# A change to a kernel

A Trainium2 kernel in raw Bass. Each change is traced through the code before it is run; then its result is given, and at the end why.

## The inputs

From the reference program:

~~~python
D_MODEL = 1024
BATCH = 1
SEQ = 512
DEPTH = 2
CHUNK = 64
RMS_EPS = 1e-6
DN_WIDTH = D_MODEL // 2
DN_DHEAD = 128
DN_HEADS = DN_WIDTH // DN_DHEAD
DN_CONV = 4
SA_WIDTH = D_MODEL // 4
SA_DHEAD = 64
SA_HEADS = SA_WIDTH // SA_DHEAD
SA_DKV = SA_DHEAD
IDX_HEADS = 4
IDX_DHEAD = 64
IDX_TOPK_MAX = 256
Q_BLOCK = 128
HG_WIDTH = D_MODEL // 4
HG_DHEAD = 64
HG_HEADS = HG_WIDTH // HG_DHEAD
D_MIX = DN_WIDTH + SA_WIDTH + HG_WIDTH
D_FF = 2816
FFN_CONV = 3
SPLIT_SIZES = (DN_WIDTH, DN_WIDTH, DN_WIDTH, DN_WIDTH, DN_HEADS, DN_HEADS,
               SA_WIDTH, SA_DKV, SA_DKV, IDX_HEADS * IDX_DHEAD, IDX_DHEAD, IDX_HEADS,
               HG_WIDTH, HG_WIDTH, HG_WIDTH, HG_WIDTH)
D_IN = sum(SPLIT_SIZES)
SPLIT_POINTS = tuple(int(p) for p in np.cumsum(SPLIT_SIZES)[:-1])
HEAD_DIM = 64
LRU_WIDTH = D_MODEL // 2
LRU_BLOCKS = LRU_WIDTH // HEAD_DIM
SB_HEADS = D_MODEL // 256
FOX_HEADS = D_MODEL // 256
SB_WIDTH = SB_HEADS * HEAD_DIM
CONV_WIDTH = 4
LRU_C = 8.0
def setup_inputs(seed=0):
    out = dict(first_inputs(seed))
    for name, value in second_inputs(seed + 1).items():
        if name != "x":
            out[name + "_2"] = value
    return out
def setup_inputs(seed=0):
    import zlib
    import numpy as np
    out = dict(_drawn_inputs(seed))
    spreads = {}
    factors = {'hg_lb': 7.337,
     'hg_norm': 2.996,
     'b_fgate_2': 34.216,
     'conv_b_2': 2.889,
     'b_rgate_2': 57.214,
     'b_igate_2': 32.888,
     'g_qk_2': 3.513}
    for name, (base, spread) in spreads.items():
        noise = np.random.default_rng([zlib.crc32(name.encode()), seed]).standard_normal(out[name].shape)
        drawn = base * np.exp(spread * noise) if base else spread * noise
        out[name] = __import__('jax').numpy.asarray(drawn.astype(out[name].dtype))
    for name, factor in factors.items():
        out[name] = (out[name] * factor).astype(out[name].dtype)
    return out
~~~

## The kernel

This version passes the check below. Parts that the changes do not touch are left out, as marked.

~~~python
from contextlib import ExitStack
import math
import numpy as np
import concourse.bass as bass
from concourse import mybir
ALU = mybir.AluOpType
ACT = mybir.ActivationFunctionType
F32 = mybir.dt.float32
FR = mybir.dt.float32r
U32 = mybir.dt.uint32
AX = mybir.AxisListType.X
ENGINES = ("pe", "act", "dve", "pool", "sp")
# ... lines 13 to 40 left out
class Window:
# ... lines 42 to 49 left out
    def add(self, a, b, active):
# ... lines 51 to 57 left out
        self.mode, self.loaded, self.moving, self.ends, self.last, self.floor = None, {}, {}, {}, 0.0, floor
# ... lines 59 to 90 left out
        self.sem, self.by, self.load, self.rests, self.n = None, 0, None, False, None
    def then_inc(self, sem, n):
        if n:
            value = self.queue.program.value
            value[sem] = value.get(sem, 0) + n
            self.sem, self.by = sem, n
            return sem, value[sem]
class Queue:
    def __init__(self, program, lane, eng):
        self.program, self.eng, self.sem, self.waits = program, eng, f"{lane}_{eng}", []
    def wait_ge(self, *pairs):
        self.waits += flat(list(pairs))
    def put(self, issue, cost, tables=None):
        s = Step(self, issue, self.waits, cost, tables)
        s.section = self.program.section
        self.waits = []
        self.program.steps.append(s)
        return s
# ... lines 109 to 112 left out
    def matmul(self, out, lhsT, rhs, **kw):
        records, n, m = 1 if lhsT.dtype == FR else 2, width(rhs), width(lhsT)
        s = self.put(lambda e: e.matmul(out, lhsT, rhs, **kw), records * max(records * n, 2 * m) / 2.4)
        s.tile, s.records, s.size = tile_of(lhsT, out), records, n
        s.out, s.stop = out, kw["stop"]
        return s
# ... lines 119 to 123 left out
    def activation(self, out, x, func, **kw):
        tables = (kw.pop("table"),) if "table" in kw else TABLES.get(func)
        kw = {k: v for k, v in kw.items() if v is not None}
        cost = 60 + 0.88 * width(out) + 90 * ("scale" in kw and not isinstance(kw["scale"], float))
        return self.put(lambda e: e.activation(out, x, func, **kw), cost, tables)
    def tensor_tensor(self, out, a, b, op):
        return self.vector(lambda e: e.tensor_tensor(out, a, b, op), width(out))
    def scalar_tensor_tensor(self, out, a, scalar, b, op0, op1, **kw):
        return self.vector(lambda e: e.scalar_tensor_tensor(out, a, scalar, b, op0, op1, **kw), width(out), 185.0 if kw else 125.0)
    def tensor_scalar(self, out, a, s1, s2, op0, *op1):
        return self.vector(lambda e: e.tensor_scalar(out, a, s1, s2, op0, *op1), width(out), 110.0, 0.8)
# ... lines 135 to 146 left out
    def copy_predicated(self, out, mask, data):
        return self.vector(lambda e: e.copy_predicated(out, mask, data), width(out))
# ... lines 149 to 158 left out
        self.pe, self.act, self.dve, self.pool, self.sp = (Queue(program, name, e) for e in ENGINES)
# ... lines 160 to 175 left out
def graph(steps):
    value, made, last = {}, {}, {}
# ... lines 178 to 182 left out
        last[s.queue] = s
# ... lines 184 to 282 left out
        for sem, value in s.waits:
# ... lines 284 to 287 left out
        for sem, value in need.items():
# ... lines 289 to 295 left out
        self.ap, self.sem, self.free, self.full = ap, sem, [], None
# ... lines 297 to 347 left out
P = 128
S = 512
# ... lines 350 to 357 left out
NEG = -1.0e30
# ... lines 359 to 373 left out
NCONST = _columns(CONST, [("ident", 128), ("ones", 128), ("blk64", 128), ("lt", 128), ("strict", 64), ("tri", 64),
                          ("eye", 64), ("nm1", 64), ("nm1t", 64), ("mb", 160), ("hm", 384), ("half", 2), ("reset", 512)])
CONST2 = {}
NCONST2 = _columns(CONST2, [("past", 128), ("ntri", 128), ("nones", 128), ("later", 128), ("sel", 4)])
def constants():
    i = np.arange(128)
    r, c = i[:, None], i[None, :]
    same = (r // 64) == (c // 64)
    r6, c6 = r % 64, np.arange(64)[None, :]
    a = np.zeros((128, NCONST), np.float32)
    def put(name, m, k=0):
        a[:, CONST[name] + k:CONST[name] + k + m.shape[1]] = m
    put("ident", r == c)
# ... lines 387 to 397 stand in the diff
    for n, b in enumerate((1, 2, 4, 8, 16, 32)):
        put("hm", (r6 // (2 * b) == c6 // (2 * b)) & (c6 // b % 2 == 1) & (r6 // b % 2 == 0), 64 * n)
    put("half", np.concatenate([r < 64, r >= 64], 1))
    put("reset", np.tile(c6 > 0, (128, 8)))
    b2 = np.zeros((128, NCONST2), np.float32)
    def put2(name, m, k=0):
        b2[:, CONST2[name] + k:CONST2[name] + k + m.shape[1]] = m
    put2("past", r < c)
    put2("ntri", -1.0 * (r >= c))
    put2("nones", -np.ones((128, 128)))
    put2("later", NEG * (c > r))
    put2("sel", -1.0 * ((r == np.arange(4)) | (r == 32 + np.arange(4))))
    return a, b2
HALVES = (slice(0, 256), slice(256, 512))
class Memory:
    def __init__(self, nc, ctx, A):
# ... lines 414 to 426 left out
        self.spinner = self.program.spinner = self.ones = self.place("spinner", [P, P], FR)
        self.program.zeros = self.place("zeros", [P, 32], FR)
        self.same64 = self.place("same64", [P, P], FR)
# ... lines 430 to 432 left out
        for i in range(4):
            t = Slot(self.place(f"tmp{i}", [P, S]))
            t.fr = self.place(f"tmp{i}r", [P, S], FR, self.top - 4 * S)
# ... lines 436 to 440 left out
        self.hh = self.place("hh", [P, NT, S], FR)
        self.hl = self.place("hl", [P, NT, S], FR)
# ... lines 443 to 445 left out
        for i, w in enumerate(self.parts.slots):
            w.hi, w.lo = self.place(f"wh{i}", [P, 1024], FR), self.place(f"wl{i}", [P, 1024], FR)
        at = self.top
        self.ah = self.place("ah", [P, NF, S], FR, at)
        self.al = self.place("al", [P, NF, S], FR, at + NF * S * 4)
        self.gv = Turn([Slot(self.place(f"gv{i}", [P, S], F32, at + 2 * NF * S * 4 + 2048 * i)) for i in range(4)] + [self.acc])
        self.mod_sum = Slot(self.place("mod_sum", [P, S], F32, 229344 - 2048))
        self.high = Slot(self.place("high", [P, S], FR, 229344 - 4096))
        layout1(self, at)
        layout2(self, at)
        self.banks = [Slot(ctx.enter_context(nc.psum_tensor(f"bank{i}", [P, S], F32))) for i in range(8)]
# ... lines 457 to 467 left out
    def place(self, name, shape, dtype=F32, at=None):
        n = (4 * int(np.prod(shape[1:])) + 31) // 32 * 32
        if at is None:
            at = self.top
            self.top += n
        assert at + n <= 229344, (name, at, n)
        return self.nc.alloc_sbuf_tensor_at(name, shape, dtype, offset=at)
    def k(self, name, n=128, i=0):
        at = CONST[name] + i
        return self.con[:, at:at + n]
    def k2(self, name, n=128, i=0):
# ... lines 479 to 486 left out
def chunk(mem, src, cols, parts=None):
    q, r, w = mem.weights, mem.raw.next(), parts or mem.parts.next()
    n = width(src)
    q.sp.wait_ge(r.free)
    landed = q.sp.dma_start(r.ap[:, 0:n], src.rearrange("p k m -> p (k m)")).then_inc(r.sem, 16)
    q.act.wait_ge(landed, w.free)
    w.hi_ready = q.act.activation(w.hi[:, 0:n], r.ap[:, 0:n], ACT.Copy).then_inc(q.act.sem, 1)
    q.dve.wait_ge(w.hi_ready)
    w.lo_ready = q.dve.tensor_tensor(w.lo[:, 0:n], r.ap[:, 0:n], w.hi[:, 0:n].bitcast(F32), ALU.subtract).then_inc(q.dve.sem, 1)
    r.free = [w.lo_ready]
    w.h = w.hi[:, 0:n].rearrange("p (k m) -> p k m", m=cols)
    w.l = w.lo[:, 0:n].rearrange("p (k m) -> p k m", m=cols)
# ... lines 499 to 516 left out
def product(mem, dram, cols, xh, xl, x_ready, bank, chunks=(8,), modulate=False):
# ... lines 518 to 522 left out
        w.free = [done]
# ... lines 524 to 531 left out
        w.free = [w.done]
# ... lines 533 to 540 left out
        w.free = [w.done]
# ... lines 542 to 548 left out
        t.free = [half.free for half in t.half]
# ... lines 550 to 556 left out
        t.free = [squared]
# ... lines 558 to 565 left out
        b.done = q.pe.matmul(b.ap[:, j:j + 1], t.ap[:, P * n:P * n + P], mem.k("ones", 1), start=start and n == 0, stop=stop and j == blocks[-1]).then_inc(q.pe.sem, 1)
    t.free = [b.done]
# ... lines 568 to 576 left out
    b.free = [mean]
# ... lines 578 to 590 left out
    stat.free, to.free, to.laid = [laid], [], laid
# ... lines 592 to 599 left out
    b.free = [s.then_inc(q.pe.sem, 1)]
# ... lines 601 to 606 left out
def normed(mem, gain, shift=None, mod_ready=None):
    used = []
    for i in range(NT):
        mem.h_ready[i] = [None, None]
    for h, c in enumerate(HALVES):
# ... lines 612 to 618 left out
        def parts(i):
            t = ts[i]
            q.act.wait_ge(t.full)
            if shift is None:
                hi = q.act.activation(mem.hh[:, i, c], t.ap[:, :], ACT.Copy).then_inc(q.act.sem, 1)
                q.dve.wait_ge(hi)
                lo = q.dve.tensor_tensor(mem.hl[:, i, c], t.ap[:, :], mem.hh[:, i, c].bitcast(F32), ALU.subtract).then_inc(q.dve.sem, 1)
            else:
                hi = q.act.activation(mem.hh[:, i, c], t.ap[:, :], ACT.Identity, bias=shift(i)).then_inc(q.act.sem, 1)
                q.dve.wait_ge(hi)
                lo = q.dve.scalar_tensor_tensor(mem.hl[:, i, c], t.ap[:, :], shift(i), mem.hh[:, i, c].bitcast(F32), ALU.add, ALU.subtract).then_inc(q.dve.sem, 1)
# ... lines 630 to 634 left out
def post_norm(mem, m, m_ready, gain):
    old = [list(r) for r in mem.x_ready]
    for h, c in enumerate(HALVES):
# ... lines 638 to 643 left out
        def add(i):
# ... lines 645 to 650 left out
        mem.r[h] = half_rstd(mem, h, mem.banks[5])
def start(mem):
    q, A, eps = mem.norm, mem.A, mem.eps
    mem.eps_set = []
# ... lines 655 to 658 left out
    mem.spinner_set = q.act.activation(mem.spinner[:, :], mem.acc.ap[:, 0:P], ACT.Copy).then_inc(q.act.sem, 1)
    mem.acc.free = [mem.spinner_set]
    mem.spinner_set = [mem.spinner_set, q.pool.memset(mem.program.zeros[:, :].bitcast(F32), 0.0).then_inc(q.pool.sem, 1)]
    preload_ln(mem)
    w = mem.weights
    mem.x_ready = [[None, None] for _ in range(NT)]
# ... lines 665 to 673 left out
    mem.small_in = w.sp.dma_start(mem.small[:, :], A["small"]).then_inc("small_in", 16)
    split(mem)
    for h, c in enumerate(HALVES):
        q, acc, tmp, b, blocks = mem.halves[h], mem.acc.half[h], Turn([t.half[h] for t in mem.tmps]), mem.banks[7], (2 * h, 2 * h + 1)
# ... lines 678 to 681 left out
        mem.r[h] = half_rstd(mem, h, b)
# ... lines 683 to 685 left out
    mem.con1_in = mem.weights.sp.dma_start(mem.con[:, 384:], mem.A["con"][:, 384:]).then_inc("con1_in", 16)
    q.act.wait_ge(mem.small_in, mem.h_ready[NT - 1])
    mem.c_ready = q.act.activation(mem.cact[:, :], mem.small[:, 2 * (W1 + W2):2 * (W1 + W2) + 8], ACT.Silu).then_inc(q.act.sem, 1)
# ... lines 689 to 712 left out
    mem.bounds = [[t[:, 16:18], t[:, 18:20], t[:, 20:22]], [t[:, 2:4], t[:, 4:6], t[:, 6:8]]]
    mem.bounds_ready = [rest, minus, least, first]
def up_geglu(mem, l):
    q, bank = mem.ffn, Turn(mem.banks[:5])
    first = together(mem, [mem.A["up1"][l, n] for n in range(3)], mem.banks[0:3])
    for f in range(NF):
# ... lines 719 to 740 left out
        hi = q.act.activation(mem.ah[:, f, :], g.ap[:, :], ACT.Copy).then_inc(q.act.sem, 1)
        q.dve.wait_ge(hi)
        lo = q.dve.tensor_tensor(mem.al[:, f, :], g.ap[:, :], mem.ah[:, f, :].bitcast(F32), ALU.subtract).then_inc(q.dve.sem, 1)
        g.free, v.free = [lo], [s]
        mem.a_ready[f] = [hi, lo]
def up_swiglu(mem, l, j):
    q, bank = mem.ffn, Turn(mem.banks[:5])
    first = together(mem, [mem.A["up2"][l, j, n] for n in range(3)], mem.banks[0:3])
    for f in range(NF):
# ... lines 750 to 754 left out
        g.free = [s]
        q.dve.wait_ge(s, done[1])
        s = q.dve.tensor_tensor(t.ap[:, :], u.ap[:, :], t.ap[:, :], ALU.mult).then_inc(q.dve.sem, 1)
        u.free = [s]
        q.act.wait_ge(s)
        hi = q.act.activation(mem.ah[:, f, :], t.ap[:, :], ACT.Copy).then_inc(q.act.sem, 1)
        q.dve.wait_ge(hi)
        lo = q.dve.tensor_tensor(mem.al[:, f, :], t.ap[:, :], mem.ah[:, f, :].bitcast(F32), ALU.subtract).then_inc(q.dve.sem, 1)
        t.free = [lo]
        mem.a_ready[f] = [hi, lo]
def down(mem, dram, xh, xl, x_ready, chunks, take, halved=1, spare=None, norm=True):
# ... lines 766 to 774 left out
    for h, c in enumerate(HALVES):
        blocks, sums = (2 * h, 2 * h + 1), mem.banks[7]
# ... lines 777 to 799 left out
        b.free = [s]
        m_ready[i] = [s, s] if h is None else [s, None] if h == 0 else [m_ready[i][0], s]
    return take
def add_x(mem, gain, mod_ready, last=False):
# ... lines 804 to 808 left out
        b.free = [s]
# ... lines 810 to 830 left out
        b.free = [done[-1]]
    mem.crow_ready, mem.crow_used = done, []
def modulation_steps(mem):
    q = mem.modulate
    for l in range(DEPTH):
# ... lines 836 to 848 left out
        for j in range(3):
            gain, sc, gt = (mem.dmod[:, l, 2 * j, :], mem.mod[:, l, 24 * j + 8:24 * j + 16],
# ... lines 851 to 894 left out
        w.free = [done]
def transposes(mem, q, b, blocks, wait):
    for n, x in enumerate(blocks):
        q.pe.wait_ge(wait, b.free)
        s = q.pe.transpose(b.ap[0:width(x), P * n:P * n + x.shape[0]], x, mem.k("ident")).then_inc(q.pe.sem, 1 if n == len(blocks) - 1 else 0)
    return s
def sum_squares(mem, q, y, y_ready, ones, b, t):
# ... lines 902 to 905 left out
    hi = q.act.activation(high.ap[:, :], y, ACT.Square).then_inc(q.act.sem, 1)
    q.pool.wait_ge(squared, hi)
    lo = q.pool.tensor_tensor(t.fr[:, :], t.ap[:, :], high.ap[:, :].bitcast(F32), ALU.subtract).then_inc(q.pool.sem, 1)
    q.pe.wait_ge(hi, b.free, mem.spinner_set, mem.same64_set)
    m = q.pe.matmul(b.ap[:, :], ones[:, :], high.ap[:, :], start=True, stop=False).then_inc(q.pe.sem, 1)
    high.free = [m, lo]
    q.pe.wait_ge(lo)
    return q.pe.matmul(b.ap[:, :], ones[:, :], t.fr[:, :], start=False, stop=True).then_inc(q.pe.sem, 1)
def head_rstd(mem, q, y, y_ready, ones, n, b, t):
    summed = sum_squares(mem, q, y, y_ready, ones, b, t)
    q.act.wait_ge(summed)
    log = q.act.activation(t.ap[:, :], b.ap[:, :], ACT.Ln, bias=mem.eps[:, 0:1], scale=1.0 / n, table="natural_log").then_inc(q.act.sem, 1)
    b.free, t.free = [log], []
    q.act.wait_ge(log)
    return q.act.activation(t.ap[:, :], t.ap[:, :], ACT.Exp, scale=-0.5).then_inc(q.act.sem, 1)
def to_mix(mem, q, i, y, y_ready, gain, r, r_ready, t, times=None, times_ready=None):
# ... lines 922 to 928 left out
    hi = q.act.activation(mem.hh[:, i, :], t.ap[:, :], ACT.Copy).then_inc(q.act.sem, 1)
    q.dve.wait_ge(hi)
    lo = q.dve.tensor_tensor(mem.hl[:, i, :], t.ap[:, :], mem.hh[:, i, :].bitcast(F32), ALU.subtract).then_inc(q.dve.sem, 1)
    t.free = [lo]
    mem.mix_ready[i] = [hi, lo]
def run(mem):
    A = mem.A
    mem.modulation = modulation_steps(mem)
    mem.out_done = []
    start(mem)
    for l in range(DEPTH):
        mem.program.section = "first", l
        mixer1(mem, l)
        mem.program.section = None
# ... lines 943 to 967 left out
def finish(mem):
    q = mem.output
    q.sp.wait_ge(mem.out_done)
    q.sp.end()
def layout1(mem, at):
    def put(name, shape, dtype=F32):
        nonlocal at
        t = mem.place(name, shape, dtype, at)
        at += (4 * int(np.prod(shape[1:])) + 31) // 32 * 32
        return t
    first = at
    mem.pairs = []
    for p in range(2):
# ... lines 981 to 989 left out
        v.qk = put(f"dqk{p}", [P, 8, 64])
        v.s = Turn([Slot(put(f"ds{p}{i}", [P, 2, P])) for i in range(2)])
        v.u = Turn([Slot(put(f"du{p}{i}", [P, 2, P])) for i in range(2)])
        if p == 0:
            mem.sz = mem.place("sz", [P, 4, S], F32, k_at)
        mem.pairs.append(v)
# ... lines 996 to 1002 stand in the diff
        w.hi, w.lo = (mem.place(f"w{n}1{i}", [P, 1024], FR, b_at + 8192 * i + 4096 * (n == "l")) for n in "hl")
    mem.av = mem.place("av", [P, 5, 64], F32, at)
    at += 1024
    mem.gs = put("gs", [P, 308])
    mem.qi, mem.ki = put("qi", [P, 4, S]), put("ki", [P, S])
    mem.ysa = mem.qi.rearrange("p (t x) s -> p t x s", x=2)[:, :, 0, :]
    mem.score = [put("b0", [P, P])] + [put(f"score{i}", [P, P * (i + 1)]) for i in range(1, 4)]
    mem.logit = [Slot(put(f"logit{i}", [P, S])) for i in range(2)]
    mem.apt = Slot(put("apt", [P, S]))
    mem.ast = [Slot(put(f"ast{i}", [P, 8])) for i in range(6)]
    mem.hq, mem.hk, mem.hb, mem.hg = (mem.place(n, [P, 2, S], F32, 16512 + 4096 * i) for i, n in enumerate(("hq", "hk", "hb", "hg")))
    mem.hi = put("hi", [P, 4, 256])
    mem.he, mem.ht = mem.acc, Turn([mem.mod_sum, Slot(put("ht", [P, S]))])
    mem.ha, mem.hkd = Slot(put("ha", [P, 8, 64])), Slot(put("hkd", [P, 4, P]))
    mem.hs = Slot(put("hs", [P, 64, 7]))
    mem.hgl = put("hgl", [P, 2, 8])
    assert at <= 229344 - 4096, at
    mem.m_mix = mem.place("m_mix", [P, NT, S], F32, first)
def mixer1(mem, l):
    A, B, tmps = mem.A, mem.banks, mem.tmps
    before = list(mem.x_ready)
    mem.high.free, mem.mod_sum.free = list(mem.crow_used), list(mem.crow_used)
    x_free = normed(mem, lambda i: mem.p1(l, "mix_pre", i))
    parked = [None] * NT
    if l:
        for i in range(NT):
            q = mem.output
            q.sp.wait_ge(mem.x_ready[i])
            parked[i] = q.sp.dma_start(A["out"][:, i, :], mem.x[:, i, :]).then_inc(f"park{i}", 16)
    x_free += parked
    mem.padded = []
    q = mem.lane("padding")
    q.pool.wait_ge(before)
    mem.padded.append(q.pool.memset(mem.qi[:, :, :], 0.0).then_inc(q.pool.sem, 1))
    for v in mem.pairs:
        for u in v.u.slots:
            q.pool.wait_ge(before)
# ... lines 1040 to 1052 left out
        projections.append(done)
        return b, done
    def spread(x, n):
        return x.unsqueeze(2).to_broadcast([x.shape[0], x.shape[1], n])
    def rep(m, n):
        return m.unsqueeze(1).to_broadcast([m.shape[0], n, m.shape[1]])
# ... lines 1059 to 1065 stand in the diff
    def gates():
        q, t = mem.lane("gates"), tmps[0]
        b, done = project(21)
        q.dve.wait_ge(done)
        k1 = q.dve.tensor_copy(mem.ki[0:64, :], b.ap[0:64, :]).then_inc(q.dve.sem, 1)
        q.dve.wait_ge(done)
        k2 = q.dve.tensor_copy(mem.ki[64:128, :], b.ap[0:64, :]).then_inc(q.dve.sem, 1)
        q.dve.wait_ge(done, t.free)
        rows = q.dve.tensor_copy(t.ap[:, :], b.ap[:, :]).then_inc(q.dve.sem, 1)
        b.free = [k1, k2, rows]
        b = B[2]
        turned = transposes(mem, q, b, [t.ap[:, P * j:P * j + P] for j in range(4)], rows)
        t.free = [turned]
        bj = b.ap[:, :].rearrange("p (j x) -> p j x", j=4)[:, :, 64:128]
        dt = rep(mem.p1(l, "dt", 0, 4), 4)
        q.dve.wait_ge(turned)
        wi = q.dve.tensor_scalar(g4["wi"], bj[:, :, 0:4], 0.0625, None, ALU.mult).then_inc(q.dve.sem, 1)
        q.dve.wait_ge(turned, mem.small_in)
        x = q.dve.tensor_tensor(g4["x"], bj[:, :, 8:12], dt, ALU.add).then_inc(q.dve.sem, 1)
        q.act.wait_ge(wi, x)
        s = q.act.activation(g4["beta"], bj[:, :, 4:8], ACT.Exp, scale=-1.0).then_inc(q.act.sem, 1)
        b.free = [wi, x, s]
        q.dve.wait_ge(s)
# ... lines 1089 to 1094 stand in the diff
        s = q.act.activation(G["e"], G["e"], ACT.Exp, scale=-1.0).then_inc(q.act.sem, 1)
        s = log1p(mem, q, G["sp"], G["e"], G["w"], G["z"], [s])
        q.dve.wait_ge(s)
        s = q.dve.scalar_tensor_tensor(G["sp"], G["x"], 0.0, G["sp"], ALU.max, ALU.add).then_inc(q.dve.sem, 1)
        q.act.wait_ge(mem.small_in, before)
# ... lines 1100 to 1109 stand in the diff
            halves.append(q.dve.tensor_scalar(gh[:, 16 * i:16 * i + 16], G["g"], mem.k("half", 1, i), None, ALU.mult).then_inc(q.dve.sem, 1))
        b = B[3]
        q.pe.wait_ge(g, b.free)
        q.pe.matmul(b.ap[:, 0:16], mem.k("lt"), G["g"], start=True, stop=True).then_inc(q.pe.sem, 1)
        q.pe.matmul(b.ap[:, 16:32], mem.k("blk64"), G["g"], start=True, stop=True).then_inc(q.pe.sem, 1)
        q.pe.wait_ge(halves)
        m = q.pe.matmul(b.ap[:, 32:64], mem.k("ones"), gh, start=True, stop=True).then_inc(q.pe.sem, 1)
        q.dve.wait_ge(m)
        sums = q.dve.tensor_copy(mem.gs[:, 128:160], b.ap[:, 0:32]).then_inc(q.dve.sem, 1)
        q.act.wait_ge(m, sums)
        last = q.act.activation(gl, b.ap[:, 32:64], ACT.Exp).then_inc(q.act.sem, 1)
        b.free = [last]
        q.act.wait_ge(sums)
        eg = q.act.activation(G["eG"], G["G"], ACT.Exp).then_inc(q.act.sem, 1)
        q.dve.wait_ge(eg, beta)
        bexp = q.dve.tensor_tensor(G["bexp"], G["eG"], G["beta"], ALU.mult).then_inc(q.dve.sem, 1)
        q.dve.wait_ge(sums)
# ... lines 1127 to 1133 stand in the diff
            for e in range(2):
                u = 4 * kind + 2 * p + e
                b, done = project(u)
                w = lambda k: mem.p1(l, "conv", 12 * k + u)
                y = dst[:, e, :]
                q.act.wait_ge(done)
                s = q.act.activation(y, b.ap[:, :], ACT.Copy, scale=w(3)).then_inc(q.act.sem, 1)
                for k in (2, 1, 0):
                    z = 3 - k
                    q.dve.wait_ge(s)
                    s = q.dve.scalar_tensor_tensor(dst[:, e, z:], b.ap[:, 0:S - z], w(k), dst[:, e, z:], ALU.mult, ALU.add).then_inc(q.dve.sem, 1)
# ... lines 1145 to 1147 left out
                if kind < 2:
                    t, b = in_tmp.next(), prep.next()
                    m = sum_squares(mem, q, y, s, mem.ones, b, t)
# ... lines 1151 to 1154 left out
                    inverse = q.act.activation(t.ap[:, :], t.ap[:, :], ACT.Exp, scale=-0.5, bias=mem.eps[:, 1:2] if kind == 0 else None).then_inc(q.act.sem, 1)
# ... lines 1156 to 1160 left out
    def dn_prepare(p, d, gt):
        q, v = mem.lane(f"dn_prepare{p}"), mem.pairs[p]
        bA, bB, bC, bM, bMT, bV, bK = mem.bA, mem.bB, mem.bC, mem.bM, mem.bMT, mem.bV, mem.bK
        q_ready, k_ready, v_ready = ([d[n, 0], d[n, 1]] for n in range(3))
        r = dict(p=p)
        def chunks(b, lhs, rhs, wait):
            for j in range(4):
                for e in range(2):
                    for h in range(2):
                        at = P * j + 64 * h
# ... lines 1171 to 1189 stand in the diff
            for x in range(2):
# ... lines 1191 to 1212 stand in the diff
        M = q.dve.tensor_tensor(bM.ap[:, :, :], cols(b), bA.ap[:, :, :], ALU.mult).then_inc(q.dve.sem, 1)
        b.free = [M]
        b = prep.next()
        qk = chunks(b, v.k, v.q, [q_ready, k_ready])
        q.dve.wait_ge(qk, decay_b)
        r["qk"] = q.dve.tensor_tensor(v.qk[:, :, :], cols(b), bB.ap[:, :, :], ALU.mult).then_inc(q.dve.sem, 1)
        b.free = [r["qk"]]
        r["q"] = []
        for e, (t, factor) in enumerate(factors):
            q.dve.wait_ge(factor, qk)
# ... lines 1223 to 1226 left out
        for x in range(8):
            for h in range(2):
                r0 = slice(64 * h, 64 * h + 64)
                q.pe.wait_ge(M, b.free)
                m = q.pe.matmul(b.ap[r0, 64 * x:64 * x + 64], bM.ap[r0, x, :], mem.k("ident")[r0, 64 * h:64 * h + 64], start=True, stop=True).then_inc(q.pe.sem, 1)
# ... lines 1232 to 1247 stand in the diff
                    r0 = slice(64 * h, 64 * h + 64)
                    to = b.ap[r0, 32 * x:32 * x + 32]
                    to = to.rearrange("p (c s) -> p c s", s=rhs.shape[-1]) if len(rhs.shape) > 3 else to
                    q.pe.wait_ge(wait, b.free)
                    m = q.pe.matmul(to, lhs[r0, x], rhs[r0, x], start=True, stop=True).then_inc(q.pe.sem, 1)
# ... lines 1253 to 1259 stand in the diff
            some = lambda b: b.ap[:, 0:256].rearrange("p (x c s) -> p x c s", x=8, s=w)
            mx = squares(b, bMT.ap, blocks(X, w, 0), [MT, xs])
            q.dve.wait_ge(mx, cleared)
            ys = q.dve.tensor_tensor(blocks(Y, w, 0), some(b), rep(mem.k("mb", 32, 32 * n), 8).rearrange("p x (c s) -> p x c s", s=w), ALU.mult).then_inc(q.dve.sem, 1)
            b.free = [ys]
            b2 = prep.next()
            yz = squares(b2, Y.ap, blocks(Z, w, 1), [ys, zs])
            if n < 4:
# ... lines 1268 to 1279 stand in the diff
        blank = q.pool.memset(mem.bZ[:, :, :], 0.0).then_inc(q.pool.sem, 1)
        for h in range(2):
            r0 = slice(64 * h, 64 * h + 64)
            q.act.wait_ge(zs, blank)
            apart.append(q.act.activation(mem.bZ[r0, :, 64 * h:64 * h + 64], Z.ap[r0, :, :], ACT.Copy).then_inc(q.act.sem, 1))
        r["kdec"], bv, bk, v_turned, k_turned = [], [], [], [], []
        for e in range(2):
# ... lines 1287 to 1291 left out
            q.dve.wait_ge(m, gt["beta"], bV.free)
            s = q.dve.tensor_tensor(bV.ap[:, e, :, :], b3, spread(G["beta"][:, h::4], P), ALU.mult).then_inc(q.dve.sem, 1)
# ... lines 1294 to 1299 left out
            q.dve.wait_ge(m, gt["bexp"], bK.free)
            s = q.dve.tensor_tensor(bK.ap[:, e, :, :], b3, spread(G["bexp"][:, h::4], P), ALU.mult).then_inc(q.dve.sem, 1)
            q.dve.wait_ge(m, gt["kdf"])
            s2 = q.dve.tensor_tensor(v.kdec[:, e, :, :], b3, spread(G["kdf"][:, h::4], P), ALU.mult).then_inc(q.dve.sem, 1)
# ... lines 1304 to 1307 left out
        for e in range(2):
# ... lines 1309 to 1313 left out
            s = q.act.activation(v.u0[:, e, :, :], b.ap[:, :].rearrange("p (j x) -> p j x", j=4), ACT.Copy).then_inc(q.act.sem, 1)
# ... lines 1315 to 1320 left out
            q.act.wait_ge(m2, k_turned, kk, qk)
            s = q.act.activation(v.wk[:, e, :], b.ap[:, :], ACT.Copy).then_inc(q.act.sem, 1)
            b.free = [s]
            r["wk"].append(s)
        Z.free = apart
        bM.free = bMT.free = [m, m2]
        bV.free, bK.free = [m], [m2]
        return r
    def dn_scan(r, gt):
# ... lines 1330 to 1333 left out
        for n in range(8):
            h, j = n % 2, n // 2
            r0, at, u = slice(64 * h, 64 * h + 64), 64 * n, v.u.next()
            if n:
# ... lines 1338 to 1342 left out
                u_ready = q.dve.tensor_tensor(u.ap[r0, :, :], v.u0[r0, :, j, :], b.ap[r0, 0:256].rearrange("p (e x) -> p e x", e=2), ALU.subtract).then_inc(q.dve.sem, 1)
# ... lines 1344 to 1348 left out
            if n < 7:
# ... lines 1350 to 1353 left out
                if n:
                    new_ready = []
                    for e in range(2):
                        g = 16 * h + 4 * j + 2 * p + e
                        q.dve.wait_ge(m, state_ready, new.free, gt["gl"])
                        new_ready.append(q.dve.scalar_tensor_tensor(new.ap[:, e, :], state.ap[:, e, :], gl[:, g:g + 1], b.ap[:, P * e:P * e + P], ALU.mult, ALU.add).then_inc(q.dve.sem, 1))
# ... lines 1360 to 1364 left out
            for e in range(2):
# ... lines 1366 to 1369 left out
                q.pe.wait_ge(u_ready, r["qk"], b.free)
                mo = q.pe.matmul(o, u.ap[:, e, :], v.qk[:, 2 * j + e, :], start=n == 0, stop=True).then_inc(q.pe.sem, 1)
            q.act.wait_ge(mo, r["q"])
            s = q.act.activation(v.q[:, :, at:at + 64], b.ap[:, 0:P].rearrange("p (e x) -> p e x", e=2), ACT.Copy).then_inc(q.act.sem, 1)
# ... lines 1374 to 1388 left out
    def dn_out(rs, zd):
        q = mem.lane("dn_out")
        for r in rs:
            v = mem.pairs[r["p"]]
            for e in range(2):
                h, rt, t = 2 * r["p"] + e, prep_tmp[0], prep_tmp[1]
                r_ready = head_rstd(mem, q, v.q[:, e, :], r["o"], mem.ones, P, prep.next(), rt)
                to_mix(mem, q, h, v.q[:, e, :], r["o"], mem.p1(l, "dn_norm"), rt, r_ready, t, mem.sz[:, h, :], zd[h])
    def heads(q, i, b, done, free, scale=None):
# ... lines 1398 to 1447 left out
    def dsa_project(free):
# ... lines 1449 to 1455 left out
        k1 = q.dve.tensor_copy(mem.ki[0:64, :], b.ap[0:64, :]).then_inc(q.dve.sem, 1)
        q.dve.wait_ge(done)
        k2 = q.dve.tensor_copy(mem.ki[64:128, :], b.ap[0:64, :]).then_inc(q.dve.sem, 1)
        q.dve.wait_ge(done, t.free)
        rows = q.dve.tensor_copy(t.ap[:, :], b.ap[:, :]).then_inc(q.dve.sem, 1)
        b.free = [k1, k2, rows]
        b = B[6]
        m = transposes(mem, q, b, [t.ap[:, P * j:P * j + P] for j in range(4)], rows)
        t.free = [m]
# ... lines 1465 to 1468 left out
        b.free = v_ready
        return q_ready, [k1, k2], v_ready
    def dsa_attend(chosen, ready):
# ... lines 1472 to 1492 left out
        def values(i, h, L, ready):
            n, q = P * (i + 1), mem.lane(f"dsa{h % 2}")
            ti, lo, b = h // 2, 64 * (h % 2), dsa.next()
# ... lines 1496 to 1510 left out
        before = None
        for i in range(4):
            for h in range(4):
                L = logits(i, h)
                if before:
                    values(*before)
                before = (i, h, *L)
# ... lines 1518 to 1543 left out
            d["gl", i] = q.pool.memset(mem.hgl[:, i, 0:1], 0.0).then_inc(q.pool.sem, 1)
# ... lines 1545 to 1572 left out
        t.free = [m]
        q.act.wait_ge(m, KD.free)
        kd = q.act.activation(KD.ap[:, :, :], b.ap[:, :].rearrange("p (j x) -> p j x", j=4), ACT.Copy).then_inc(q.act.sem, 1)
        b.free = [kd]
# ... lines 1577 to 1586 left out
        KD.free = [m]
# ... lines 1588 to 1592 left out
        t.free, b.free = [states], [states]
# ... lines 1594 to 1607 left out
        a = q.dve.tensor_tensor(AT.ap[:, :, :], cols(b), rep(mem.k("eye", 64), 8), ALU.mult).then_inc(q.dve.sem, 1)
        b.free = [a]
# ... lines 1610 to 1659 left out
        t.free, AT.free, SN.free = [m], [m], [m]
        q.act.wait_ge(m, s, e2)
        y = q.act.activation(mem.hb[:, ti, :], b.ap[:, :], ACT.Copy).then_inc(q.act.sem, 1)
        b.free = [y]
# ... lines 1664 to 1670 left out
    gt = gates()
# ... lines 1672 to 1682 left out
    mem.projected = list(projections)
    mem.mix_ready = [None] * NT
    dn_out([r0, r1], zd)
    q = mem.lane("dsa_out")
    for i in range(2):
        q.act.wait_ge(attended, mem.projected)
        hi = q.act.activation(mem.hh[:, 4 + i, :], mem.ysa[:, i, :], ACT.Copy).then_inc(q.act.sem, 1)
        q.dve.wait_ge(hi)
        lo = q.dve.tensor_tensor(mem.hl[:, 4 + i, :], mem.ysa[:, i, :], mem.hh[:, 4 + i, :].bitcast(F32), ALU.subtract).then_inc(q.dve.sem, 1)
# ... lines 1692 to 1698 left out
        mem.x_ready[i] = [q.sp.dma_start(mem.x[:, i, :], A["out" if l else "x"][:, i, :]).then_inc(f"x_back{i}", 16)] * 2
    m_ready = [[None, None] for _ in range(NT)]
    for w in mem.spare1:
        w.free = [b.free for b in (mem.bA, mem.bB, mem.bC, mem.bM, mem.bMT, mem.bV, mem.bK)]
# ... lines 1703 to 1705 left out
def layout2(mem, at):
    def put(name, shape, dtype=F32):
        nonlocal at
        t = mem.place(name, shape, dtype, at)
        at += (4 * int(np.prod(shape[1:])) + 31) // 32 * 32
        return t
    low, end = mem.free2
# ... lines 1713 to 1718 left out
    mem.ntri, mem.nones, mem.sel = small("ntri", [P, P], FR), small("nones", [P, P], FR), small("sel", [P, 4], FR)
    mem.lsm, mem.ftm, mem.g8 = small("lsm", [P, 40]), small("ftm", [P, 16]), small("g8", [P, 2])
    mem.wr, mem.wi = put("wr", [P, 4, P]), put("wi", [P, 4, P])
    mem.lru = Turn([Slot() for i in range(2)])
    mem.spare2 = [Slot(), Slot()]
    for i, (L, w) in enumerate(zip(mem.lru.slots, mem.spare2)):
        w.hi, w.lo = (mem.place(f"w{n}2{i}", [P, 1024], FR, at + 4096 * (n == "l")) for n in "hl")
        L.u, L.r, L.i, L.a, L.g = (put(f"l{n}{i}", [P, S]) for n in "uriag")
    mem.ylru = put("ylru", [P, 4, S])
    mem.sq, mem.sk = put("sbq", [P, 2, S]), put("sbk", [P, 4, S])
    mem.sv, mem.fv = put("sbv", [P, 4, 256]), put("fxv", [P, 4, 256])
    mem.ssl = mem.place("ssl", [P, 1280], FR, at)
    mem.ssp, mem.sw = Slot(put("ssp", [P, 1280])), Slot(put("sw", [P, 1280]))
# ... lines 1732 to 1740 left out
def mixer2(mem, l, gate, mod_ready):
    A, B, tmps = mem.A, mem.banks, mem.tmps
    before = list(mem.x_ready)
# ... lines 1744 to 1815 left out
    def fox_project():
        q, d, b2, tmp = mem.lane("fox_in"), {}, B[7], Turn(tmps[2:4])
# ... lines 1818 to 1833 left out
    def fox_gates():
# ... lines 1835 to 1862 left out
        hi = q.act.activation(both[0:4, :], e, ACT.Copy).then_inc(q.act.sem, 1)
        q.dve.wait_ge(hi)
        lo = q.dve.tensor_tensor(both[32:36, :], e, both[0:4, :].bitcast(F32), ALU.subtract).then_inc(q.dve.sem, 1)
# ... lines 1866 to 1873 left out
    def fox_attention(ready, v_ready, columns, rows):
# ... lines 1875 to 1898 left out
        def values(ti, hp, i, L, l_ready):
            h, lo, q, n, pt = 2 * ti + hp, 64 * hp, mem.lane(f"fox{i % 2}"), P * (i + 1), mem.fpt.next()
# ... lines 1901 to 1915 left out
        before, sums, multiplied = None, [], []
        for ti in range(2):
            for hp in range(2):
                for i in range(4):
                    L = logits(ti, hp, i)
                    if before:
                        values(*before)
                    before = (ti, hp, i, *L)
        values(*before)
        return [done[0:2], done[2:4]]
    def sb_attention(ready, v_ready, columns, rows):
        done, banks, bo, tmp, start = [], Turn(B[2:4]), B[4], Turn(tmps[0:2]), [0, 512, 896, 1152]
        sp, w = mem.ssp, mem.sw
        for ti in range(2):
            for hp in range(2):
                h, lo = 2 * ti + hp, 64 * hp
# ... lines 1932 to 2105 left out
    def put(base, table, name, m):
        k = base + table[name]
        small[:, k:k + m.shape[1]] = m
# ... lines 2109 to 2155 left out
~~~

## The check

Each version is built for the chip and then run in the instruction-level simulator with its race detector on. The run must end, and the outputs must be finite and agree with the reference within bounds. A version can fail by a data race, a semaphore race, a deadlock, NaN or inf, wrong values, a read of memory that it has not written, or a refusal by the build. The simulator fills memory that was never written with NaN and refuses most reads of bytes that still belong to an earlier tile.

## Change 1, to the kernel above

~~~diff
--- before.py
+++ after.py
@@ -387,11 +387,11 @@
     put("ones", np.ones((128, 128)))
     put("blk64", same)
     put("lt", same & (r <= c))
-    put("strict", c6 < r6)
-    put("tri", c6 >= r6)
+    put("strict", NEG * (c6 >= r6))
+    put("tri", NEG * (c6 < r6))
     put("eye", c6 == r6)
-    put("nm1", -1.0 * ((r6 % 2 == 1) & (c6 == r6 - 1)))
-    put("nm1t", -1.0 * ((c6 % 2 == 1) & (r6 == c6 - 1)))
+    put("nm1", 1.0 * ((r6 % 2 == 1) & (c6 == r6 - 1)))
+    put("nm1t", 1.0 * ((c6 % 2 == 1) & (r6 == c6 - 1)))
     for n, b in enumerate((2, 4, 8, 16, 32)):
         even = np.array([c for c in range(64) if c // b % 2 == 0])[None, :]
         put("mb", (r6 // (2 * b) == even // (2 * b)) & (r6 // b % 2 == 1), 32 * n)
@@ -996,7 +996,6 @@
     b_at = at
     mem.bA, mem.bB, mem.bC, mem.bM, mem.bMT = (Slot(put(n, [P, 8, 64])) for n in ("bA", "bB", "bC", "bM", "bMT"))
     mem.bZ = mem.place("bZ", [P, 8, P], F32, b_at + 2048 * 3)
-    mem.bM.fr, mem.bMT.fr = (mem.place(f"b{i}r", [P, S], FR, b_at + 2048 * i) for i in (3, 4))
     mem.bV, mem.bK = Slot(put("bV", [P, 2, 4, P])), Slot(put("bK", [P, 2, 4, P]))
     mem.spare1 = [Slot(), Slot()]
     for i, w in enumerate(mem.spare1):
@@ -1059,7 +1058,7 @@
     def cols(b):
         return b.ap[:, :].rearrange("p (x s) -> p x s", s=64)
     G = {}
-    for n, name in enumerate(("x", "e", "w", "z", "wi", "beta", "sp", "g", "G", "GL", "eG", "bexp", "kdf", "ghi", "glo")):
+    for n, name in enumerate(("x", "e", "w", "z", "wi", "beta", "sp", "g", "G", "GL", "eG", "bexp", "kdf", "nbeta")):
         G[name] = mem.gs[:, 16 * n:16 * n + 16]
     gh, gl, ea = mem.gs[:, 240:272], mem.gs[:, 272:304], mem.gs[:, 304:308]
     g4 = {n: v.rearrange("p (j h) -> p j h", j=4) for n, v in G.items()}
@@ -1089,6 +1088,8 @@
         s = q.dve.tensor_scalar(G["beta"], G["beta"], 1.0, None, ALU.add).then_inc(q.dve.sem, 1)
         q.dve.wait_ge(s)
         beta = q.dve.reciprocal(G["beta"], G["beta"]).then_inc(q.dve.sem, 1)
+        q.dve.wait_ge(beta)
+        nbeta = q.dve.tensor_scalar(G["nbeta"], G["beta"], -1.0, None, ALU.mult).then_inc(q.dve.sem, 1)
         q.act.wait_ge(x)
         s = q.act.activation(G["e"], G["x"], ACT.Abs).then_inc(q.act.sem, 1)
         q.act.wait_ge(s)
@@ -1100,10 +1101,6 @@
         a = q.act.activation(ea, mem.p1(l, "a_log", 0, 4), ACT.Exp).then_inc(q.act.sem, 1)
         q.dve.wait_ge(s, a)
         g = q.dve.scalar_tensor_tensor(g4["g"], g4["sp"], -1.0, rep(ea, 4), ALU.mult, ALU.mult).then_inc(q.dve.sem, 1)
-        q.act.wait_ge(g)
-        hi = q.act.activation(G["ghi"].bitcast(FR), G["g"], ACT.Copy).then_inc(q.act.sem, 1)
-        q.dve.wait_ge(hi)
-        lo = q.dve.tensor_tensor(G["glo"].bitcast(FR), G["g"], G["ghi"], ALU.subtract).then_inc(q.dve.sem, 1)
         halves = []
         for i in range(2):
             q.dve.wait_ge(g)
@@ -1127,7 +1124,7 @@
         s = q.dve.tensor_tensor(G["kdf"], G["GL"], G["G"], ALU.subtract).then_inc(q.dve.sem, 1)
         q.act.wait_ge(s)
         kdf = q.act.activation(G["kdf"], G["kdf"], ACT.Exp).then_inc(q.act.sem, 1)
-        return dict(wi=wi, beta=beta, g=[hi, lo], G=sums, bexp=bexp, kdf=kdf, gl=last, ki=[k1, k2])
+        return dict(wi=wi, beta=beta, nbeta=nbeta, g=g, G=sums, bexp=bexp, kdf=kdf, gl=last, ki=[k1, k2])
     def dn_project(p):
         q, v, d = mem.lane("dn_in"), mem.pairs[p], {}
         for kind, dst in enumerate((v.q, v.k, v.v)):
@@ -1171,19 +1168,15 @@
                         q.pe.wait_ge(wait, b.free)
                         m = q.pe.matmul(b.ap[64 * h:64 * h + 64, 64 * (2 * j + e):64 * (2 * j + e) + 64], lhs[:, e, at:at + 64], rhs[:, e, at:at + 64], start=True, stop=True).then_inc(q.pe.sem, 1)
             return m
-        factors, differences, strict, sums = [], [], [], []
-        for e, low in enumerate((bM, bMT)):
+        factors, differences, sums = [], [], []
+        for e in range(2):
             h, t, b = 2 * p + e, prep_tmp[e], prep.next()
-            for ap, free, g in ((t.fr[:, :], t.free, "ghi"), (low.fr[:, :], low.free, "glo")):
-                q.pool.wait_ge(gt["g"], free)
-                s = q.pool.tensor_tensor(ap.rearrange("p (j s) -> p j s", j=4), spread(G[g][:, h::4], P), rep(mem.k("lt"), 4), ALU.mult).then_inc(q.pool.sem, 1)
-                q.pe.wait_ge(s, b.free)
-                m = q.pe.matmul(b.ap[:, :], mem.ones[:, :], ap, start=g == "ghi", stop=g == "glo").then_inc(q.pe.sem, 1)
-            low.free = [m]
+            for j in range(4):
+                q.pe.wait_ge(gt["g"], b.free)
+                m = q.pe.matmul(b.ap[:, P * j:P * j + P], G["g"][:, 4 * j + h:4 * j + h + 1].to_broadcast([P, P]), mem.k("lt"), start=True, stop=True).then_inc(q.pe.sem, 1)
             sums.append((t, b, m))
-        for e in range(2):
-            q.pool.wait_ge(gt["beta"], bC.free)
-            strict.append(q.pool.tensor_tensor(bC.ap[:, e::2, :], spread(G["beta"][:, 2 * p + e::4], 64), rep(mem.k("strict", 64), 4), ALU.mult).then_inc(q.pool.sem, 1))
+        q.act.wait_ge(mem.con1_in, before, bC.free)
+        x_eye = q.act.activation(bC.ap[:, :, :], rep(mem.k("eye", 64), 8), ACT.Copy).then_inc(q.act.sem, 1)
         for e, (t, b, m) in enumerate(sums):
             h = 2 * p + e
             b4 = b.ap[:, :].rearrange("p (j b s) -> p j b s", j=4, b=2)
@@ -1191,22 +1184,20 @@
                 r0 = slice(64 * x, 64 * x + 64)
                 q.dve.wait_ge(m, gt["G"], bB.free)
                 differences.append(q.dve.tensor_tensor(bB.ap[r0, e::2, :], spread(G["G"][r0, h::4], 64), b4[r0, :, x, :], ALU.subtract).then_inc(q.dve.sem, 1))
-            q.act.wait_ge(m, differences)
+            q.act.wait_ge(m, differences, t.free)
             s = q.act.activation(t.ap[:, :], b.ap[:, :], ACT.Exp).then_inc(q.act.sem, 1)
             b.free = [s]
             factors.append((t, s))
         q.dve.wait_ge(differences, bA.free)
-        below = q.dve.tensor_scalar(bA.ap[:, :, :], bB.ap[:, :, :], 0.0, None, ALU.min).then_inc(q.dve.sem, 1)
+        below = q.dve.tensor_tensor(bA.ap[:, :, :], bB.ap[:, :, :], rep(mem.k("strict", 64), 8), ALU.add).then_inc(q.dve.sem, 1)
         q.act.wait_ge(below)
         s = q.act.activation(bA.ap[:, :, :], bA.ap[:, :, :], ACT.Exp).then_inc(q.act.sem, 1)
-        q.pool.wait_ge(s, strict)
-        decay_a = q.pool.tensor_tensor(bA.ap[:, :, :], bA.ap[:, :, :], bC.ap[:, :, :], ALU.mult).then_inc(q.pool.sem, 1)
+        q.pool.wait_ge(s, gt["nbeta"])
+        decay_a = q.pool.tensor_tensor(bA.ap[:, :, :].rearrange("p (j e) s -> p j e s", e=2), bA.ap[:, :, :].rearrange("p (j e) s -> p j e s", e=2), g4["nbeta"][:, :, 2 * p:2 * p + 2].unsqueeze(3).to_broadcast([P, 4, 2, 64]), ALU.mult).then_inc(q.pool.sem, 1)
         q.dve.wait_ge(below)
-        s = q.dve.tensor_scalar(bB.ap[:, :, :], bB.ap[:, :, :], -1.0, 0.0, ALU.mult, ALU.min).then_inc(q.dve.sem, 1)
+        s = q.dve.scalar_tensor_tensor(bB.ap[:, :, :], bB.ap[:, :, :], -1.0, rep(mem.k("tri", 64), 8), ALU.mult, ALU.add).then_inc(q.dve.sem, 1)
         q.act.wait_ge(s)
-        s = q.act.activation(bB.ap[:, :, :], bB.ap[:, :, :], ACT.Exp).then_inc(q.act.sem, 1)
-        q.pool.wait_ge(s)
-        decay_b = q.pool.tensor_tensor(bB.ap[:, :, :], bB.ap[:, :, :], rep(mem.k("tri", 64), 8), ALU.mult).then_inc(q.pool.sem, 1)
+        decay_b = q.act.activation(bB.ap[:, :, :], bB.ap[:, :, :], ACT.Exp).then_inc(q.act.sem, 1)
         b = prep.next()
         kk = chunks(b, v.k, v.k, k_ready)
         q.dve.wait_ge(kk, decay_a, bM.free)
@@ -1232,16 +1223,14 @@
         q.act.wait_ge(m, bMT.free)
         MT = q.act.activation(bMT.ap[:, :, :], cols(b), ACT.Copy).then_inc(q.act.sem, 1)
         b.free = [MT]
-        X, Z, Y = bA, bB, bC
-        q.dve.wait_ge(M)
-        s = q.dve.tensor_tensor(X.ap[:, :, :], bM.ap[:, :, :], rep(mem.k("nm1", 64), 8), ALU.mult).then_inc(q.dve.sem, 1)
-        q.dve.wait_ge(s)
-        xs = q.dve.tensor_tensor(X.ap[:, :, :], X.ap[:, :, :], rep(mem.k("eye", 64), 8), ALU.add).then_inc(q.dve.sem, 1)
-        bM.free = [s, MT]
-        q.pool.wait_ge(MT, r["qk"])
-        s = q.pool.tensor_tensor(Z.ap[:, :, :], bMT.ap[:, :, :], rep(mem.k("nm1t", 64), 8), ALU.mult).then_inc(q.pool.sem, 1)
-        q.pool.wait_ge(s)
-        zs = q.pool.tensor_tensor(Z.ap[:, :, :], Z.ap[:, :, :], rep(mem.k("eye", 64), 8), ALU.add).then_inc(q.pool.sem, 1)
+        X, Z, Y = bC, bB, bA
+        q.act.wait_ge(r["qk"])
+        z_eye = q.act.activation(Z.ap[:, :, :], rep(mem.k("eye", 64), 8), ACT.Copy).then_inc(q.act.sem, 1)
+        q.dve.wait_ge(M, x_eye)
+        xs = q.dve.copy_predicated(X.ap[:, :, :], rep(mem.k("nm1", 64), 8).bitcast(U32), bM.ap[:, :, :]).then_inc(q.dve.sem, 1)
+        bM.free = [xs, MT]
+        q.dve.wait_ge(MT, z_eye)
+        zs = q.dve.copy_predicated(Z.ap[:, :, :], rep(mem.k("nm1t", 64), 8).bitcast(U32), bMT.ap[:, :, :]).then_inc(q.dve.sem, 1)
         def squares(b, lhs, rhs, wait):
             for x in range(8):
                 for h in range(2):
@@ -1253,7 +1242,7 @@
             return m
         def blocks(x, w, u):
             return x.ap[:, :, :].rearrange("p x (c u s) -> p x c u s", u=2, s=w)[:, :, :, u, :]
-        q.pool.wait_ge(decay_a)
+        q.pool.wait_ge(M)
         cleared = q.pool.memset(blocks(Y, 2, 1), 0.0).then_inc(q.pool.sem, 1)
         for n in range(5):
             w, b = 2 << n, prep.next()
@@ -1268,12 +1257,12 @@
                 b = prep.next()
                 xy = squares(b, Z.ap, blocks(Y, w, 0), [ys, zs])
                 q.dve.wait_ge(xy, xs, mx)
-                xs = q.dve.tensor_tensor(blocks(X, w, 0), blocks(X, w, 0), some(b), ALU.subtract).then_inc(q.dve.sem, 1)
+                xs = q.dve.tensor_tensor(blocks(X, w, 0), blocks(X, w, 0), some(b), ALU.add).then_inc(q.dve.sem, 1)
                 b.free = [xs]
                 q.pool.wait_ge(yz, xy)
                 cleared = q.pool.memset(blocks(Y, 2 * w, 1), 0.0).then_inc(q.pool.sem, 1)
             q.dve.wait_ge(yz, zs, xy)
-            zs = q.dve.tensor_tensor(blocks(Z, w, 1), blocks(Z, w, 1), some(b2), ALU.subtract).then_inc(q.dve.sem, 1)
+            zs = q.dve.tensor_tensor(blocks(Z, w, 1), blocks(Z, w, 1), some(b2), ALU.add).then_inc(q.dve.sem, 1)
             b2.free = [zs]
         X.free, Y.free, apart = [mx], [yz], []
         q.pool.wait_ge(mx, bM.free)
~~~

### Trace

1. The diff, hunk by hunk.
 - Constants: `strict` and `tri` become additive (-1e30 on excluded entries). `nm1` and `nm1t` become +1.0 / 0.0.
 - Layout: the views `bM.fr` and `bMT.fr` go. No address moves.
 - `G`: index 13 `ghi` becomes `nbeta`; index 14 `glo` goes.
 - `gates`: a DVE write of `nbeta` is added, the `hi`/`lo` split is removed, and the dict gives `nbeta=nbeta, g=g`.
 - `dn_prepare`: four fp32 matmuls per `e` replace pool products plus two FR matmuls. `x_eye` fills bC. The strict-by-beta products go.
 - Decays: masks are added before Exp, and bA is multiplied by `nbeta` on pool.
 - Inverse: X, Z, Y become bC, bB, bA. They are seeded by eye copies plus `copy_predicated`, the `cleared` memset waits on M, and both subtracts become adds.

2. Additive masks. Old A was exp(min(d,0)) * beta * (c<r), with d = G[r]-G[c]. New A is exp(d + strict), where strict is -1e30 at c>=r and -0.0 at c<r. Kept entries have d at or below zero up to rounding, because g is minus a positive product, so losing the clamp cannot overflow. Excluded ones have argument near -1e30, whose Exp is 0. For B, `-1.0 * bB + tri` excludes c<r and keeps c>=r, where -d <= 0. Both sides match the old masks. `NEG * bool` fits float32.

3. Sign of the inverse. Is each old minus accounted for once? bA now carries -beta, so bM holds M' = -M, and bMT holds its transpose. Old X seed: eye + (-1)*M at `nm1`. New: eye, with M' written where `nm1` is nonzero, at c = r-1 for odd r, where eye is zero. The values are the same. In the loop, `mx` gives M'X, masked into Y' = -Y. `xy` is X Y', so X must add; `yz` is Y'^T Z, so Z must add. Both lines read `ALU.add`. For n=0..3 X changes, and for n=0..4 Z changes. No printed reader of bM outside this chain expects +M.

4. Predicate bits. The masks are bitcast to U32: 1.0 is nonzero, and 1.0*False is +0.0, all zero bits. The old -1.0*False would have been -0.0, with a set sign bit, but that factor was changed. The mask is `[P,8,64]` with a zero step on the 8, 4 bytes to 4 bytes. Mask and data are SBUF tiles starting at partition 0, so the two-quadrant start hazard of the Vector engine does not arise.

5. The cumulative sum matmul. For p=0, e=0, j=0, lhsT is `G["g"][:, 0:1].to_broadcast([P, P])` and rhs is `mem.k("lt")`, both F32 and in SBUF. out[m,n] = sum over k of g[k]*lt[k,n], independent of m: the prefix sum that ones times (g*lt) gave. j=3 writes columns 384:512, the end of the 2 KiB bank. Could four `start=True` matmuls in one bank destroy each other? The Trainium skill's PSUM page says the first-matmul flag clears bits over the bank, not data, and none of the four accumulates later. They finish in issue order by its TensorE page, so `m` from j=3 covers all four. The last `m` is what `differences` and the factor Exp wait on.

6. Ordering of `G["g"]`. `gt["g"]` is now `g`, the DVE write itself, and PE waits on it. The removed `hi`/`lo` waits guarded only the removed slices. `lt` was already read by a PE matmul in `gates` behind the same `g`, and the new reads wait on that token too.

7. `nbeta`. Bytes are columns 208:224 of `gs`; `gh` starts at 240 and `sums` fills 128:160, so there is no overlap. DVE waits on `beta`, then writes. The pool reader waits on `gt["nbeta"]`. Its operand: g4 is [P,4,4], the slice 2p:2p+2 gives [P,4,2], broadcast to [P,4,2,64]. bA index x = 2j+e splits as (j e), so batch j and head 2p+e line up. Three free dimensions match what `ys` already gives tensor_tensor. All operands are SBUF, legal on pool. The write in the next layer follows that layer's projection, which rests on an x produced after the whole mixer.

8. The moved wait on the temporary. The old pool write of `t.fr` waited on `t.free`. The first write of t is now the ACT Exp, and its wait reads `q.act.wait_ge(m, differences, t.free)`. That line carries the removed wait.

9. bM and bMT after removal of the early FR writes. The M write waits on `bM.free`, and MT waits on `bMT.free`. `bM.free = [xs, MT]` names the DVE reader, and MT covers the PE transposes. bZ starts at b_at + 6144 and spans 4096 bytes, exactly bM and bMT. `blank` waits on mx (n=4) and `bM.free`. Is the first `zs`, now the DVE reader of bMT, behind that? mx n=4 waits on xs of n=3, which waits on xy, which waits on zs. The chain closes it.

10. bC as X. `x_eye` is the first writer; it waits on `mem.con1_in, before, bC.free`. For p=0, `before` is the same guard that the other overlays of this region use. For p=1, `bC.free` is [mx] of n=4, the last reader of X, since xy and yz read only Y and Z. `xs` waits on M and x_eye.

11. bB as Z. It is read by `below`, rewritten for decay B, then read by the `qk` product. `z_eye` waits on `r["qk"]`, the last of these. zs waits on MT and z_eye. `Z.free = apart` guards the next pair's differences.

12. bA as Y. M reads bA on DVE; could the pool memset of `blocks(Y, 2, 1)` overtake it? The wait is now `q.pool.wait_ge(M)`, which bars it. At n=0 ys writes the u=0 columns after `cleared` and mx, so together all of bA is fresh before xy. A middle trip, n=2 (w=8): cleared has waited on yz and xy of n=1. At n=4 Y is read by yz only, and `Y.free = [yz]` guards the next `below`.

13. PSUM sharing. `differences` on DVE and the Exp on ACT read one bank; the Exp waits on all differences so far. decay_b is now an ACT token, and the consumer `q.dve.wait_ge(qk, decay_b)` takes it by name. z_eye reads SBUF only.

14. Deadlock. x_eye of p=1 waits on mx of p=0, and later ACT steps of that lane queue behind it. Every token waited on comes from a step traced earlier, so no cycle forms in the printed steps.

15. Constants on other engines. `below` now reads `strict` on DVE; DVE already reads `half`, of the same DMA, in `gates` before `differences` can run. `eye` on ACT has its own wait on con1_in; the `nm1` reads follow x_eye and z_eye.

16. Left-out lines could use `tri`, `strict`, `ghi` or `bM.fr` elsewhere, notably in the third mixer. None of the printed lines does, and nothing is inferred from them.

17. Weighing. No fault was found in sign, mask, lifetime or operand shape. The riskiest new access is the pool clear of bA as Y while M may still read it, closed by `q.pool.wait_ge(M)`. Next is the zero-step fp32 stationary operand, about which the Trainium skill states no prohibition. The forecast is that the version passes.

Verdict before the run: it passes the check (chance of passing: 87 in 100).

### Result

The version passed the check.

## Why change 1 passed

A near version read memory that it had not written, or went out of bounds:

~~~text
RuntimeError: Attempt to read data for sbuf tensor con_51 (id: 8) accessed memory that's uninitialized
~~~

From that version to this one:

~~~diff
--- before.py
+++ after.py
@@ -1176,5 +1176,5 @@
                 m = q.pe.matmul(b.ap[:, P * j:P * j + P], G["g"][:, 4 * j + h:4 * j + h + 1].to_broadcast([P, P]), mem.k("lt"), start=True, stop=True).then_inc(q.pe.sem, 1)
             sums.append((t, b, m))
-        q.act.wait_ge(mem.con_in, bC.free)
+        q.act.wait_ge(mem.con1_in, before, bC.free)
         x_eye = q.act.activation(bC.ap[:, :, :], rep(mem.k("eye", 64), 8), ACT.Copy).then_inc(q.act.sem, 1)
         for e, (t, b, m) in enumerate(sums):
~~~

The change adds a new reader of the constants. `x_eye` copies `mem.k("eye", 64)` into bC on ACT, near the head of the pair's work.

From the printed `_columns` list, `ident`, `ones` and `blk64` take columns 0:384, and `lt`, `strict` and `tri` take 384:640, so `eye` is 640:704. The DMA that signals `con1_in` writes `mem.con[:, 384:]`, which includes those columns.

The line that keeps the read right is `q.act.wait_ge(mem.con1_in, before, bC.free)`. The later `nm1` and `nm1t` predicates come from the same DMA. They are ordered too, since the DVE copies wait on `x_eye` and on `z_eye`, an ACT step traced after it.

The near version waited on `mem.con_in, bC.free`. Its message names `con_51` as uninitialized. It names no instruction, but this wait is the only difference, so `con_in` evidently does not cover `eye`; the line that issues its DMA is left out. The new wait also adds `before`, which orders the write of bC after the earlier work on x. What `before` prevents by itself was not run.

The rule is the check's own, that unwritten memory may as a rule not be read, together with the column ranges in the code.

On a chip. No chip run of this version is shown, and a pass in the simulator leaves that open.

The trace in hindsight. The forecast was right. Step 15 decided it with "`eye` on ACT has its own wait on con1_in", and step 10 quoted the full wait. Neither worked out that `eye` sits at 640:704, past the split at 384, and the final weighing named the clear of bA instead. 

The pass settles step 17's doubt about the zero-step fp32 stationary operand for build and simulator only. Step 15's cover for `strict` through `half` rests on that DMA being complete before `half` is read, and no printed line of `gates` waits for it. Step 7's claim about the next layer's write and step 10's about other overlays lean on left-out lines.

To carry over. When a change adds an early read of a constant table loaded by several DMAs, compute the columns read and check that the read's waits cover, directly or through other steps, the DMA that writes those columns.
